# A change to a kernel

A Trainium2 kernel in Tile. Each change is traced through the code before it is run; then its result is given, and at the end why.

## The inputs

From the reference program:

~~~python
D_MODEL = 1024
BATCH = 1
SEQ = 256
DEPTH = 1
GRID_W = 64
CTX_LEN = 256
N_MOD = 6
EPS = 1e-6
MLA_HEADS = 4
MLA_Q_RANK = 256
MLA_KV_RANK = 128
MLA_NOPE = 128
MLA_ROPE = 64
MLA_V = 128
MLA_QK = MLA_NOPE + MLA_ROPE
ROPE_AXIS = MLA_ROPE // 2
ROPE_BASE = 10000.0
Q_BLOCK = 128
ML_HEADS = 4
ML_QK = 64
ML_V = 128
ML_CHUNK = 64
CONV_W = 3
FGATE_BIAS_LO = 3.0
FGATE_BIAS_HI = 6.0
MLA_COLS = MLA_Q_RANK + MLA_KV_RANK + MLA_ROPE
ML_COLS = 2 * ML_HEADS * ML_QK + 2 * ML_HEADS * ML_V + 4 * ML_HEADS
IN_COLS = MLA_COLS + ML_COLS
MIX_WIDTH = MLA_HEADS * MLA_V + ML_HEADS * ML_V
PEER_HEADS = 8
N_KEYS = 128
N_EXPERTS = N_KEYS * N_KEYS
PEER_DK = 256
PEER_DKH = PEER_DK // 2
PEER_TOPK = 16
PEER_BLOCK = 128
DEPTH_2 = 2
HEAD_DIM = 64
N_ATTN_HEADS = 8
ATTN_WIDTH = N_ATTN_HEADS * HEAD_DIM
DILATED_PATTERNS = ((128, 1), (512, 4), (2048, 16))
ROPE_THETA = 10000.0
NEG_INF = -1e30
N_DELTA_HEADS = 4
DELTA_DK = 128
DELTA_DV = 128
DELTA_K_WIDTH = N_DELTA_HEADS * DELTA_DK
def setup_inputs(seed=0):
    out = dict(first_inputs(seed))
    for name, value in second_inputs(seed + 1).items():
        if name != "x":
            out[name + "_2"] = value
    return out
def setup_inputs(seed=0):
    import zlib
    import numpy as np
    out = dict(_drawn_inputs(seed))
    spreads = {}
    factors = {'g_norm1': 8.0,
     'g_cq': 8.0,
     'g_ckv': 8.0,
     'g_qn': 8.0,
     'g_kn': 8.0,
     'b_igate': 64.0,
     'g_mlstm': 51.064,
     'g_norm2': 22.992,
     'ffn_conv_b_2': 26.751,
     'dn_norm_w_2': 8.0,
     'norm_pre_mix_2': 4.618,
     'norm_post_mix_2': 7.254,
     'norm_pre_ffn_2': 5.313,
     'norm_post_ffn_2': 7.549}
    for name, (base, spread) in spreads.items():
        noise = np.random.default_rng([zlib.crc32(name.encode()), seed]).standard_normal(out[name].shape)
        drawn = base * np.exp(spread * noise) if base else spread * noise
        out[name] = __import__('jax').numpy.asarray(drawn.astype(out[name].dtype))
    for name, factor in factors.items():
        out[name] = (out[name] * factor).astype(out[name].dtype)
    return out
~~~

## The kernel

This version passes the check below. Parts that the changes do not touch are left out, as marked.

~~~python
from contextlib import ExitStack
import numpy as np
import concourse.bass as bass
import concourse.tile as tile
from concourse import mybir
F32 = mybir.dt.float32
F32R = mybir.dt.float32r
BF = mybir.dt.bfloat16
U32 = mybir.dt.uint32
AF = mybir.ActivationFunctionType
OP = mybir.AluOpType
AX = mybir.AxisListType
PSUM = bass.MemoryType.PSUM
P = 128
D = 1024
T = 256
KD = D // P
# ... lines 18 to 20 left out
ML_H = 4
CH = 32
NB = T // CH
PH, NKEY, TOPK = 8, 128, 16
NJ1 = 48
LAG = 3
AH, HD = 8, 64
DH = 4
FF = 2816
NFF = FF // P
def consts():
    u = np.arange(P)[:, None]
    s = np.arange(P)[None, :]
    one = np.ones((P, P), np.float32)
    low = (u > s).astype(np.float32)
    upi = (u <= s).astype(np.float32)
    upp = (u < s).astype(np.float32)
    lowi = (u >= s).astype(np.float32)
    c = {}
    c["ident"] = np.eye(P, dtype=np.float32)
    seq = np.concatenate([one, one, one, low, upi, one, upp, one, one, lowi], 1)
    cb = s // CH
    pre_f = (u < CH * cb).astype(np.float32)
    loc_f = ((u >= CH * cb) & (u <= s)).astype(np.float32)
    pre_b = (u >= CH * cb + CH).astype(np.float32)
    loc_b = ((u < CH * cb + CH) & (u >= s)).astype(np.float32)
# ... lines 47 to 59 left out
    c["pm"] = np.concatenate([pm.reshape(P, -1), qm.reshape(P, -1)], 1)
    sel = np.zeros((ML_H, NB, ML_H, 2, P), np.float32)
    for h in range(ML_H):
# ... lines 63 to 65 left out
    c["sel"] = sel.reshape(ML_H * NB, ML_H * 2 * P)
    am = np.zeros((P, 2, 2, 512), np.float32)
    for blk in range(2):
        t = (np.arange(P) + blk * P)[:, None]
        k = np.arange(T)[None, :]
        am[:, 0, blk, T:] = np.where(k <= t, 0.0, NEG)
        am[:, 1, blk, T:] = np.where(k >= t, 0.0, NEG)
    c["amask"] = am.reshape(P, -1)
    half = ROPE // 4
    inv = (10000.0 ** (-np.arange(half, dtype=np.float64) * (2.0 / (2 * half))))
    tt = np.arange(T)
    rows, cols = tt // 64, tt % 64
    cos = np.zeros((P, T)); sin = np.zeros((P, T))
    perm = np.zeros((P, P), np.float32)
    for p in range(P):
        r = p % ROPE
        a = (rows if r < 2 * half else cols).astype(np.float64)
        i = r % (2 * half)
        ang = (a.astype(np.float32) * np.float32(inv[i % half])).astype(np.float64)
        cos[p] = np.cos(ang)
        sin[p] = np.sin(ang) * (-1.0 if i < half else 1.0)
        q = p + half if i < half else p - half
        perm[q, p] = 1.0
    c["rope1"] = np.concatenate([cos, sin], 1).astype(np.float32)
# ... lines 90 to 94 left out
    for p in range(P):
        i = p % HD
        ang = (tt.astype(np.float32) * np.float32(inv[i % hd2])).astype(np.float64)
# ... lines 98 to 120 left out
def host(inp):
# ... lines 122 to 131 left out
    sl = [_fm(w, np.concatenate([r(256, 448), r(384, 448)])), _fm(w, r(0, 256)),
# ... lines 133 to 143 left out
    wp = g["w_pq"][0].reshape(KD, P, 8, 256).transpose(2, 1, 0, 3)
# ... lines 145 to 169 left out
    for l in range(2):
        w = g["w_in_2"][l]
        sl = [_fm(w, c) for c in cols2]
# ... lines 173 to 198 left out
        self.hi, self.lo = hi, lo
# ... lines 200 to 203 left out
class Kern:
    def __init__(self, nc, tc, I, out, dbg=None):
        self.nc, self.tc, self.I, self.out = nc, tc, I, out
        self.dbg = dbg or {}
        self.mods = {}
        self.spool = None
    def bank(self, shape=(P, 512)):
        return self.ps.tile([P, 512], F32, tag="b", name="b")
    def mm3(self, out, L, R, start, stop):
        mm = self.nc.tensor.matmul
        mm(out, L.hi, R.hi, start=start, stop=False, skip_group_check=True)
        mm(out, L.hi, R.lo, start=False, stop=False, skip_group_check=True)
        mm(out, L.lo, R.hi, start=False, stop=stop, skip_group_check=True)
    def mm(self, out, l, r, start=True, stop=True):
        self.nc.tensor.matmul(out, l, r, start=start, stop=stop, skip_group_check=True)
    def split(self, src, shape, hi="act", lo="dve"):
# ... lines 220 to 222 left out
    def split_into(self, dst, src, hi="act", lo="dve"):
        nc = self.nc
        if hi == "act":
            nc.scalar.activation(dst.hi, src, AF.Copy)
        else:
            nc.vector.tensor_copy(dst.hi, src)
        e = nc.vector if lo == "dve" else nc.gpsimd
        e.tensor_tensor(dst.lo, src, dst.hi.bitcast(F32), op=OP.subtract)
# ... lines 231 to 233 left out
    def raw(self, src, n=2048):
        raw = self.wpool.tile([P, 2048], F32, tag="raw", name="raw", bufs=3)
        self.nc.sync.dma_start(raw[:, :n], src)
        return raw[:, :n]
    def wtile(self, n):
        pool, bufs = self.spool or (self.wpool, 2)
        h = pool.tile([P, 1024], F32R, tag="wh", name="wh", bufs=bufs)
        l = pool.tile([P, 1024], F32R, tag="wl", name="wl", bufs=bufs)
        return Split(h, l)[:, :n]
    def wsplit(self, src, n=1024, **kw):
        s = self.wtile(n)
        if len(src.shape) == 3:
            s = s.r("p (k c) -> p k c", k=src.shape[1])
        self.split_into(s, src, **kw)
        return s
    def upmm(self, w, hT, out):
        for k in range(KD):
            self.mm3(out, w[:, k], hT[k], k == 0, k == KD - 1)
        return out
    def row_sums(self, out, i, n, t):
        self.mm(out[:n, :t.shape[1]], self.pick[:, 7 - i:7 - i + n], t, start=(i == 0), stop=(i == n - 1))
    def row_cols(self, out, rows):
        n, m = rows.shape
        r = self.S([n, m], name="rc")
        self.nc.scalar.activation(r, rows, AF.Copy)
        for b in range(m // P):
            self.mm(out[:, b * n:(b + 1) * n], r[:, b * P:(b + 1) * P], self.ident[:n, :n])
    def rsqrt_steps(self, src, n, scale):
        a, t, r, q = [self.S([P, n], name="rq") for _ in range(4)]
# ... lines 263 to 284 left out
    def rsqrt_cols(self, src, n, scale):
        g = self.rsqrt_steps(src, n, scale)
        while True:
            try:
                next(g)
            except StopIteration as e:
                return e.value
    def bcast_row(self, out, col, start=True):
        self.mm(out, col.to_broadcast([P, P]), self.ident, start=start)
    def dump(self, name, ap):
        if name in self.dbg:
            if isinstance(ap, list):
                for i in range(4):
                    self.nc.sync.dma_start(self.dbg[name][:, i // 2, i % 2 * 512:(i % 2 + 1) * 512], ap[i])
            else:
                self.nc.sync.dma_start(self.dbg[name], ap)
    def S(self, shape, dt=F32, name="t"):
        n = (2 if dt == BF else 4) * int(np.prod(shape[1:]))
        c = min(c for c in self.classes if n <= c)
        return self.pool.tile(list(shape), dt, tag=f"c{c}", name=name, bufs=self.classes[c])
# ... lines 305 to 309 left out
    def build(self):
        nc, tc, I = self.nc, self.tc, self.I
        with ExitStack() as es:
            cp = self.cp = es.enter_context(tc.tile_pool(name="cp", bufs=1))
            self.vec = cp.tile(list(I["vec"].shape), F32, name="vec")
            self.ident = cp.tile([P, P], F32, name="ident")
# ... lines 316 to 319 left out
            self.half = cp.tile([P, 2], F32, name="half")
            nc.vector.memset(self.half, 0.0)
# ... lines 322 to 324 left out
            nc.vector.memset(self.half[0:64, 0:1], 1.0)
            nc.vector.memset(self.half[64:128, 1:2], 1.0)
            self.rp = es.enter_context(tc.tile_pool(name="rp", bufs=1, side="right", reuse_waits="tile"))
            self.xpool = ExitStack()
            self.x = self.xpool.enter_context(tc.tile_pool(name="xx", bufs=1, side="right")).tile([P, 2, D], F32, name="x")
            self.X = [self.x[:, b, h * 512:(h + 1) * 512] for b in range(2) for h in range(2)]
            nc.sync.dma_start(self.x, I["x"])
            self.ps = es.enter_context(tc.tile_pool(name="ps", bufs=8, space=PSUM, reuse_waits="tile"))
            self.wpool = es.enter_context(tc.tile_pool(name="wp", bufs=2, reuse_waits="tile"))
            ys = self.block1()
            acc = self.peer(ys)
            self.block2(acc)
    def R(self, shape=(P, 512), dt=F32):
        return self.rp.tile(list(shape), dt, tag="r", name="r", bufs=8)
    def block1(self):
        nc, tc, I = self.nc, self.tc, self.I
# ... lines 341 to 343 left out
        epool = early.enter_context(tc.tile_pool(name="ep", bufs=1))
        self.pool, self.classes = epool, {128: 8}
        cx = epool.tile([P, 2, D], F32, name="cx")
        nc.sync.dma_start(cx, I["ctx"])
        nc.sync.dma_start(self.ident, I["ident"])
        nc.sync.dma_start(self.vec, I["vec"])
        cc = self.S([P, KD, 2], name="cc")
        nc.sync.dma_start(cc, I["cc"])
        s2 = self.S([P, KD, 2], name="s2")
        nc.scalar.activation(s2, cc, AF.Silu)
        self.s2 = self.cp.tile([P, KD, 32], F32, name="s2p")
# ... lines 355 to 361 left out
        rs = self.rsqrt_cols(ss, 4, 1.0 / D)
        xn = []
# ... lines 364 to 370 stand in the diff
                                       op0=OP.add, op1=OP.mult)
        hT = []
        for c in range(KD):
            pt = self.bank()
            for i in range(4):
                nc.tensor.transpose(pt[:, i * P:(i + 1) * P], xn[i][:, c * P:(c + 1) * P], self.ident)
            h = Split(self.R(dt=F32R), hpool.tile([P, 512], F32R, name=f"hTl{c}"))
            h32 = epool.tile([P, 512], F32, tag="h32", name="h32", bufs=2)
# ... lines 379 to 389 stand in the diff
        early.close()
        b1 = ExitStack()
# ... lines 392 to 408 stand in the diff
        proj(sb, 1, LAT, pcq[:, T:])
        ml = {}
        def lane_in():
            wgr = self.S([P, KD, 16], name="wgr")
# ... lines 413 to 415 left out
            wg = self.split(wgr, [P, KD, 16])
            pg = self.bank()
            for k in range(KD):
                self.mm3(pg[:16], wg[:, k], hT[k], k == 0, k == KD - 1)
            gt = self.S([16, 512], name="gt")
            nc.scalar.activation(gt, pg[:16], AF.Copy)
            yield
            pt = self.bank()
            for i in range(4):
                self.mm(pt[:, i * 16:(i + 1) * 16], gt[:, i * P:(i + 1) * P], self.ident[:16, :16])
            gate = self.S([P, 4, 16], name="gate")
            nc.vector.tensor_tensor(gate, pt[:, :64].rearrange("p (a b) -> p a b", a=4),
                                    bg[:, None, :].to_broadcast([P, 4, 16]), op=OP.add)
            yield
            for si, (nm, sl) in enumerate((("k", slice(0, 512)), ("q", LAT))):
                sb = slab(2 + si)
                n = sl.stop - sl.start
                ml[nm] = []
                for f in range(2):
                    pq = self.bank()
                    proj(sb, f, sl, pq[:, :n])
# ... lines 437 to 440 left out
                    nc.scalar.activation(uv, pv, AF.Copy, scale=tap(1))
# ... lines 442 to 445 left out
                    nc.scalar.activation(u, u, AF.Silu)
                    if nm == "q":
# ... lines 448 to 469 stand in the diff
                po = self.bank()
                for f in range(2):
                    proj(sb, f, LAT, po[:, f * T:(f + 1) * T])
                    yield
                nc.scalar.activation(og[:, 2 * hf:2 * hf + 2], po.rearrange("p (f t) -> p f t", f=2), AF.Sigmoid)
            for h in range(ML_H):
                nc.vector.tensor_scalar(og[:, h], og[:, h], self.v("gml", h), None, op0=OP.mult)
            yield
        def lane():
            yield from lane_in()
# ... lines 480 to 492 stand in the diff
                kk = 2 * k2 + k
# ... lines 494 to 499 stand in the diff
        for hf in range(2):
            pb = self.bank()
            for i in range(4):
                self.bcast_row(pb[:, i * P:(i + 1) * P], mod[:, m0 + hf * 4 + i, 0:1])
            self.nc.scalar.activation(gb[hf], pb, AF.Copy)
        return gb
    def join(self, ys, row, post, out=None):
        nc = self.nc
        ss = self.S([P, 4], name="jss")
        s2 = self.S([P, 4], name="js2")
        ts = []
        for i, y in enumerate(ys):
            if post:
                self.mark = nc.scalar.activation(self.S([P, 512], name="jj"), y, AF.Square,
                                                 accum_out=ss[:, i:i + 1])
            t = self.S([P, 512], name="jt")
            nc.vector.tensor_tensor(t, y, row[i % 2], op=OP.mult)
            ts.append(t)
        self.dg = [None, None]
        def total(s, b):
            t = self.S([P, 1], name="jtt")
            nc.vector.tensor_tensor(t, s[:, 2 * b:2 * b + 1], s[:, 2 * b + 1:2 * b + 2], op=OP.add)
            return t
        def chain(b):
            if post:
                t = total(ss, b)
                yield
                rs = yield from self.rsqrt_steps(t, 1, 1.0 / D)
            for hf in range(2):
                xs = self.X[2 * b + hf]
                if post:
                    nc.vector.scalar_tensor_tensor(xs, ts[2 * b + hf], rs, xs, op0=OP.mult, op1=OP.add)
                else:
                    nc.vector.tensor_tensor(xs, ts[2 * b + hf], xs, op=OP.add)
                if out is not None:
                    nc.sync.dma_start(out[b * P:(b + 1) * P, hf * 512:(hf + 1) * 512], xs)
                else:
                    ins = nc.scalar.activation(self.S([P, 512], name="jj"), xs, AF.Square,
                                               accum_out=s2[:, 2 * b + hf:2 * b + hf + 1])
                    if not post:
                        self.mark = ins
                yield
            if out is None:
                t = total(s2, b)
                yield
                rs = yield from self.rsqrt_steps(t, 1, 1.0 / D)
                self.dg[b] = self.S([P, P], name="jdg")
                nc.scalar.activation(self.dg[b], self.ident, AF.Copy, scale=rs)
        self.lanes(chain(0), chain(1))
    def features(self, pair, scale, bias=None):
        nc = self.nc
        out = []
        for c in range(KD):
            pt = self.bank()
            o = slice(0, T)
            for b in range(2):
                self.mm(pt[:, b * P:(b + 1) * P], self.X[2 * b + c // 4][:, c % 4 * P:(c % 4 + 1) * P], self.dg[b])
            h = pair()
            out.append(h)
            if bias is None:
                nc.scalar.activation(h.hi, pt[:, o], AF.Copy, scale=scale[:, c:c + 1])
                nc.vector.scalar_tensor_tensor(h.lo, pt[:, o], scale[:, c:c + 1], h.hi.bitcast(F32),
                                               op0=OP.mult, op1=OP.subtract)
            else:
                h32 = self.S([P, T], name="h32")
                nc.scalar.activation(h.hi, pt[:, o], AF.Identity, bias=bias[:, c:c + 1], scale=scale[:, c:c + 1])
                nc.vector.tensor_scalar(h32, pt[:, o], scale[:, c:c + 1], bias[:, c:c + 1], op0=OP.mult, op1=OP.add)
                nc.vector.tensor_tensor(h.lo, h32, h.hi.bitcast(F32), op=OP.subtract)
        return out
    def peer(self, ys):
        nc, tc, I = self.nc, self.tc, self.I
        st = ExitStack()
        pool = st.enter_context(tc.tile_pool(name="pe", bufs=1, reuse_waits="tile"))
        a2 = pool.tile([P, KD], F32, name="a2")
        nc.vector.scalar_tensor_tensor(a2, self.mods[2][:, 0:8, 0], 1.0, self.v("g2", 0, 8), op0=OP.add, op1=OP.mult)
        sbq = self.raw(I["w_pq"][0]).rearrange("p (k c) -> p k c", k=KD)
        pre = self.wsplit(sbq[:, :, 0:P])
        nt = ExitStack()
        self.pool = nt.enter_context(tc.tile_pool(name="nt", bufs=1, side="right", reuse_waits="tile"))
        self.classes = {128: 20, 512: 2, 1024: 2, 2048: 7}
        self.join(ys, self.row(self.mods[1], 0, [self.S([P, 512], name="gb") for _ in range(2)]), False)
        self.dump("x1", self.x)
        hT = self.features(self.pair, a2, self.mods[1][:, 8:16, 0])
        xs = nc.dram_tensor("x_wait", [P, 2 * D], F32).ap()
        for i in range(4):
            nc.sync.dma_start(xs[:, i * 512:(i + 1) * 512], self.X[i])
        nt.close()
        self.xpool.close()
        acc = [self.bank() for _ in range(4)]
        IJW = [pool.tile([P, T], F32, name=n) for n in ("It", "Jt", "Wt", "nJt", "nWt")]
# ... lines 590 to 595 left out
        def up(j, slab, lo):
            w = self.wsplit(slab[:, (j % 2) * D:(j % 2 + 1) * D], lo=lo).r("p (k c) -> p k c", k=KD)
            return self.upmm(w, hT, self.bank()[:, :T])
        def first():
            for j in range(NJ1):
                if j % 2 == 0:
                    sb = self.raw(I["eu"][j // 2])
                pa = up(j, sb, "dve" if j % 4 == 3 else "pool")
# ... lines 604 to 609 left out
        def second():
            for hp in range(16):
                if hp == 0:
                    sb, w = sbq, pre
                else:
                    if hp % 2 == 0:
                        sb = self.raw(I["w_pq"][hp // 2]).rearrange("p (k c) -> p k c", k=KD)
# ... lines 617 to 639 left out
        K1 = lambda shape, dt: pool.tile(shape, dt, tag="k2", name="k1", bufs=6)
# ... lines 641 to 645 left out
        for t0 in range(0, T, 4):
            n, m = t0 // 32, t0 // 4 % 8
            j = NJ1 + n
            if m == 0:
                if j % 2 == 0:
                    sb = self.raw(I["eu"][j // 2])
# ... lines 652 to 659 left out
            oi = pool.tile(B, F32, tag="k2", name="ohi", bufs=6)
            oj = pool.tile(B, F32, tag="k2", name="ohj", bufs=6)
# ... lines 662 to 667 left out
            nc.scalar.activation(oj[:, 3], oj[:, 3], AF.Relu, scale=IJW[4][:, t0 + 3:t0 + 4],
                                 bias=IJW[2][:, t0 + 3:t0 + 4])
# ... lines 670 to 679 left out
        for j in range(NJ1, NKEY):
            if j in early:
                pa = early[j]
            else:
                if j % 2 == 0:
                    sb = self.raw(I["eu"][j // 2])
# ... lines 686 to 692 left out
        for j in range(NKEY):
            if j % 2 == 0:
                sb = self.raw(I["ev"][:, j * D:(j + 2) * D])
# ... lines 696 to 699 left out
            for i in range(4):
                b, hf = divmod(i, 2)
# ... lines 702 to 716 left out
    def choose(self, tp, SV, SI, IJW):
# ... lines 718 to 720 left out
        for b in range(2):
# ... lines 722 to 761 left out
            pt = self.bank()
# ... lines 763 to 769 left out
    def glanes(self, *gens):
        gens = list(gens)
        while gens:
            for g in list(gens):
                try:
                    next(g)
                except StopIteration:
                    gens.remove(g)
            yield
    def lanes(self, *gens):
        for _ in self.glanes(*gens):
            pass
    def pipe(self, units, depth=1):
        live = []
# ... lines 784 to 793 left out
    def ada(self, part, b0):
        for _ in self.ada_steps(part):
            pass
        return self.mods[part]
    def ada_steps(self, part):
        nc = self.nc
        pa = self.bank()
        for k in range(KD):
            wa = self.raw(self.I["w_ada"][part, k])
            for j in range(4):
                nc.tensor.matmul(pa[32 * j:32 * j + 32], self.s2[:, k], wa[:, j * 512:(j + 1) * 512],
                                 start=(k == 0), stop=(k == KD - 1), tile_position=(0, 32 * j),
                                 skip_group_check=True)
            yield
        rows = self.cp.tile([P, 512], F32, tag="arow", name="arow")
        nc.scalar.activation(rows, pa, AF.Copy)
        pt = self.bank()
        for q in range(4):
            nc.tensor.transpose(pt[:, q * P:(q + 1) * P], rows[:, q * P:(q + 1) * P], self.ident)
        mod = self.cp.tile([P, 16, 2], F32, name=f"mod{part}")
        pv = pt.rearrange("p (q j r) -> p j q r", q=4, j=4)
        bias = self.v("b_ada", part * 16, 16).rearrange("p (j q) -> p j q", j=4)
        mv = mod.rearrange("p (j q) c -> p j q c", j=4)
        for c in range(2):
            nc.vector.tensor_tensor(mv[:, :, :, c], pv[:, :, :, c], bias, op=OP.add)
        self.mods[part] = mod
        yield
    def decays(self, gate):
        nc, I = self.nc, self.I
        mseq = self.S([P, 14 * P], name="mseq")
        nc.sync.dma_start(mseq, I["mseq"])
        pm = self.S([P, 12 * NB], name="pm")
        nc.sync.dma_start(pm, I["pm"])
        selr = self.S([ML_H * NB, ML_H * 2 * P], name="selr")
        nc.sync.dma_start(selr, I["sel"])
        sel = self.S([ML_H * NB, ML_H, 2, P], F32R, name="sel")
        nc.vector.tensor_copy(sel.rearrange("p h b t -> p (h b t)"), selr)
        amr = self.S([P, 4, 512], name="amr")
        nc.sync.dma_start(amr, I["amask"].rearrange("p (a b) -> p a b", a=4))
        am = self.S([P, 4, 512], BF, name="am")
        nc.gpsimd.tensor_copy(am, amr)
        z = gate[:, :, 8:16]
        sh = [P, 4, 8]
        t = [self.S(sh, name="lf") for i in range(6)]
        nc.vector.scalar_tensor_tensor(t[0], z, -1.0, z, op0=OP.mult, op1=OP.min)
        nc.scalar.activation(t[1], t[0], AF.Exp)
        nc.vector.tensor_scalar(t[2], t[1], 1.0, None, op0=OP.add)
        nc.scalar.activation(t[3], t[2], AF.Ln)
        nc.vector.scalar_tensor_tensor(t[4], t[2], -1.0, t[1], op0=OP.add, op1=OP.subtract)
        nc.vector.reciprocal(t[5], t[2])
        nc.vector.tensor_tensor(t[4], t[4], t[5], op=OP.mult)
# ... lines 845 to 851 stand in the diff
        pl = self.bank()
        one = self.ones
        B3 = [P, ML_H, NB]
        fl = lambda x: x.rearrange("p h b -> p (h b)")
        for d in range(2):
            hs = slice(d * 4, d * 4 + 4)
            m1 = pm[:, d * 4 * NB:(d + 1) * 4 * NB].rearrange("p (u b) -> p u b", b=NB)
            m2 = pm[:, 8 * NB + d * 2 * NB:8 * NB + (d + 1) * 2 * NB].rearrange("p (u b) -> p u b", b=NB)
            l1 = self.S([P, 4, ML_H, NB], name="l1")
            l2 = self.S([P, 2, ML_H, NB], name="l2")
            l3 = self.S([P, 4, ML_H, NB], name="l3")
            for ub in range(4):
                nc.vector.tensor_tensor(l1[:, ub], lf[:, ub, hs, None].to_broadcast(B3),
                                        m1[:, ub, None, :].to_broadcast(B3), op=OP.mult)
                nc.vector.tensor_copy(l3[:, ub], ig[:, ub, hs, None].to_broadcast(B3))
# ... lines 867 to 872 stand in the diff
                jobs.append((l3[:, ub], self.ident, ub * P))
            if d == 0:
# ... lines 875 to 890 left out
            r[d] = self.split(pr, [ML_H * NB, 512])
            pre = mseq[:, (10 + 2 * d) * P:(11 + 2 * d) * P]
            loc = mseq[:, (11 + 2 * d) * P:(12 + 2 * d) * P]
            for blk in range(2):
                o = ((d * 2 + blk) * 2) * 4
                ubs = [0, 1] + ([2] if d == 0 and blk == 1 else []) + ([3] if d == 1 and blk == 0 else [])
                for i, ub in enumerate(ubs):
                    self.mm(pl[:, o:o + 4], one, lf[:, ub, hs], start=(i == 0), stop=False)
                self.mm(pl[:, o:o + 4], pre, lf[:, 2 + blk, hs], start=False)
# ... lines 900 to 906 stand in the diff
        hsq, hs, PTs = {}, {}, {}
        def unit(h, blk):
            b0 = (h % 2) * 64
            hd = slice(b0, b0 + 64)
            tq = slice(blk * P, (blk + 1) * P)
# ... lines 912 to 918 left out
            for d in range(2):
                Dp = self.bank()
                l = sel[:, h, blk]
                self.mm(Dp, l, r[d].hi, start=True, stop=False)
                self.mm(Dp, l, r[d].lo, start=False, stop=True)
                Dm = self.S([P, 512], name="Dm")
                nc.vector.tensor_tensor_reduce(Dm, Dp, am[:, d * 2 + blk], scale=1.0,
# ... lines 926 to 929 left out
            nc.vector.tensor_tensor(tiny[:, 2:4], tiny[:, 0:2], preloc[:, :, blk, 1, h], op=OP.subtract)
# ... lines 931 to 952 left out
            for d in range(2):
                for sc in range(4):
                    self.mm(ph[:, :T], vS[:, sc, h * P:(h + 1) * P], PT[d][:, sc], n == 0, n == 7)
                    n += 1
            t = self.R((P, 2, T))
            hsq[h], hs[h] = t[:, 0], t[:, 1]
# ... lines 959 to 976 stand in the diff
        dg = self.S([P, P], name="dg")
        nc.scalar.activation(dg, self.ident, AF.Copy, scale=col)
        pt = self.bank()
        for sc in range(n):
            self.mm(pt[:, sc * P:(sc + 1) * P], Pm[:, sc * P:(sc + 1) * P], dg)
        pv = pt[:, :n * P].rearrange("p (s t) -> p s t", s=n)
        if alt:
            nc.vector.tensor_copy(dst[:, :, tq], pv)
        else:
            nc.scalar.activation(dst[:, :, tq], pv, AF.Copy)
# ... lines 987 to 994 left out
    def mla(self, pkv, pkr, pcq, mix):
        nc, I = self.nc, self.I
# ... lines 997 to 1005 left out
        nc.scalar.activation(sq, pkv, AF.Square)
        sqq = self.S([P, 512], name="sqq")
        nc.scalar.activation(sqq, pcq, AF.Square)
        ckv = self.S([P, 512], name="ckv")
        nc.scalar.activation(ckv, pkv, AF.Copy, scale=self.v("gckv"))
        cq = self.S([P, 2, T], name="cq")
        for f in range(2):
            nc.scalar.activation(cq[:, f], pcq[:, f * T:(f + 1) * T], AF.Copy, scale=self.v("gcq", f))
        kr = self.S([P, 512], name="kr")
        nc.scalar.activation(kr, pkr, AF.Copy, scale=self.v("kn", 1))
        krsq = self.S([P, 512], name="krsq")
        nc.scalar.activation(krsq, pkr, AF.Square)
        pss = self.bank()
        for i in range(4):
            self.mm(pss[:, i:i + 1], sq[:, i * P:(i + 1) * P], self.ones[:, 0:1])
        for blk in range(2):
# ... lines 1022 to 1029 stand in the diff
        nc.vector.tensor_tensor(ckv, pb, ckv, op=OP.mult)
        pb2 = self.bank()
        for i in range(2):
            self.bcast_row(pb2[:, i * P:(i + 1) * P], rq[:, i:i + 1])
# ... lines 1034 to 1042 left out
        wk = self.wsplit(wukv[:, :512], 512)
        for h in range(MLA_H):
            pk = self.bank()
            self.mm3(pk, wk[:, h * P:(h + 1) * P], ckvS, True, True)
            k = self.S([P, 512], name="mk")
            nc.vector.tensor_scalar(k, pk, self.v("kn", 0), None, op0=OP.mult)
# ... lines 1049 to 1056 stand in the diff
        nc.scalar.activation(ssr, pssk[:, 16:20], AF.Copy)
        ssk = self.S([P, 4, 4], name="ssk")
        nc.vector.tensor_tensor(ssk, pssk[:, :16].rearrange("p (h i) -> p h i", h=4),
                                ssr[:, None, :].to_broadcast([P, 4, 4]), op=OP.add)
        rkk = self.rsqrt_cols(ssk.rearrange("p h i -> p (h i)"), 16, 1.0 / QK)
# ... lines 1062 to 1064 left out
        for f in range(6):
            if f % 2 == 0:
                wq = self.wsplit(wuq[:, :, f * P:(f + 2) * P], 512)
            pq = self.bank()
            for k in range(2):
                self.mm3(pq[:, :T], wq[:, k, (f % 2) * P:(f % 2 + 1) * P], cqS[:, k], k == 0, k == 1)
# ... lines 1071 to 1073 left out
            q = self.S([P, T], name="mq")
            qS.append(q)
            if f < 4:
# ... lines 1077 to 1086 stand in the diff
                o = pssq[:, h * 2 + blk:h * 2 + blk + 1]
                ts = slice(blk * P, (blk + 1) * P)
                self.mm(o, qsq[h][:, ts], self.ones[:, 0:1], stop=False)
                self.mm(o, qsq[4 + h // 2][:, ts], self.half[:, h % 2:h % 2 + 1], start=False)
        rqq = self.rsqrt_cols(pssq[:, :8], 8, 1.0 / QK)
        nc.vector.tensor_scalar(rqq, rqq, float(QK) ** -0.5, None, op0=OP.mult)
        yield
        wv = self.wsplit(wukv[:, 512:], 512)
        vS = self.S([P, 4, 512], name="mv")
        for i in range(4):
            pv = self.bank()
            self.mm3(pv, ckvS[:, i * P:(i + 1) * P], wv, True, True)
            nc.scalar.activation(vS[:, i], pv, AF.Copy)
        yield
        PTs, rkbs = {}, {}
        def unit(h, blk):
            hd = slice((h % 2) * 64, (h % 2) * 64 + 64)
            tq = slice(blk * P, (blk + 1) * P)
            if blk == 0:
                pb = self.bank()
                for i in range(4):
                    self.bcast_row(pb[:, i * P:(i + 1) * P], rkk[:, h * 4 + i:h * 4 + i + 1])
# ... lines 1109 to 1133 left out
        yield from self.pipe([unit(h, blk) for h in range(MLA_H) for blk in range(2)])
# ... lines 1135 to 1137 left out
    def block2(self, ys):
        nc, tc, I = self.nc, self.tc, self.I
        st = ExitStack()
        self.pool = st.enter_context(tc.tile_pool(name="b2", bufs=1, reuse_waits="tile"))
        self.classes = {128: 40, 512: 8, 1024: 46, 2048: 28, 4096: 3}
        row, post = self.gb, False
        K = self.K = {}
        for l in range(2):
            self.vec2 = self.pool.tile(list(I[f"vec2{l}"].shape), F32, tag="vec2", name="vec2", bufs=2)
            nc.sync.dma_start(self.vec2, I[f"vec2{l}"])
            ys = self.mixer(l, ys, row, post)
            row, post = self.post_row(l, 0), True
            ys = self.ffn(l, ys, row)
            row = self.post_row(l, 1)
# ... lines 1152 to 1162 left out
    def mixer(self, l, ys, row, post):
        nc, tc, I = self.nc, self.tc, self.I
        def slab(i, k=KD):
            return self.raw(I[f"wi{l}"][i]).rearrange("p (k c) -> p k c", k=k)
        sb0 = slab(0)
# ... lines 1168 to 1173 left out
        hT = self.features(lambda: self.SS([P, T], "h"), self.v2("npm", 0, 8))
        def proj(sb, f, out, w=None):
            if w is None:
                w = self.wsplit(sb[:, :, f * P:(f + 1) * P], lo="pool" if f else "dve")
            self.upmm(w, hT, out)
# ... lines 1179 to 1182 left out
        pt = self.bank()
        for b in range(2):
            self.mm(pt[:, b * 8:(b + 1) * 8], gt[:, b * P:(b + 1) * P], self.ident[:8, :8])
        gate = self.S([P, 2, 8], name="gate")
        nc.vector.tensor_copy(gate.rearrange("p b c -> p (b c)"), pt[:, :16])
        c, late, mix = [], [], [None] * 8
        zg = self.S([P, DH, T], name="zg")
        out = []
        def lane():
            for si in range(6):
                sb = slab(si) if si else sb0
                for f in range(2):
                    i = si * 2 + f
                    pq = self.bank()
                    with tc.issue_after(self.mark.ins):
                        proj(sb, f, pq[:, :T], None if i else pre)
                    u = self.S([P, T], name="u")
                    nc.scalar.activation(u, pq[:, :T], AF.Copy, scale=self.v2("dc", 36 + i))
                    for j in range(1, 4):
                        nc.vector.scalar_tensor_tensor(u[:, j:], pq[:, :T - j], self.v2("dc", 12 * (3 - j) + i),
                                                       u[:, j:], op0=OP.mult, op1=OP.add)
                    late.append(u)
                    if i >= 5:
                        with tc.issue_after(self.last_exp.ins):
                            for u in late:
                                nc.scalar.activation(u, u, AF.Silu)
                        c.extend(late)
                        late.clear()
                    yield
            for si in range(2):
                sb = slab(6 + si)
                pz = self.bank()
                for f in range(2):
                    proj(sb, f, pz[:, f * T:(f + 1) * T])
                    yield
                nc.scalar.activation(zg[:, 2 * si:2 * si + 2], pz.rearrange("p (f t) -> p f t", f=2), AF.Silu)
            nc.vector.tensor_scalar(zg, zg, self.v2("dn"), None, op0=OP.mult)
            yield from self.attn(l, hT, slab, proj, mix, out)
        self.lanes(lane(), self.delta(c, gate, zg, mix))
        for k2 in range(2, 4):
# ... lines 1223 to 1225 left out
    def project(self, l, k2, mix, out):
        sb = self.raw(self.I[f"wo{l}"][k2]).rearrange("p (k c) -> p k c", k=2)
        for k in range(2):
            w = self.wsplit(sb[:, k])
            kk = 2 * k2 + k
            for i in range(4):
                b, hf = divmod(i, 2)
                self.mm3(out[i], mix[kk][:, b * P:(b + 1) * P], w[:, hf * 512:(hf + 1) * 512], kk == 0, kk == 7)
            yield
    def attn(self, l, hT, slab, proj, mix, out):
# ... lines 1236 to 1241 left out
        for hf in range(2):
            sb = slab(12 + hf, 4)
            for k2 in range(2):
                w = self.wsplit(sb[:, 2 * k2:2 * k2 + 2])
                for b in range(2):
                    for k in range(2):
                        kk = hf * 4 + k2 * 2 + k
# ... lines 1249 to 1252 left out
        def heads(g):
            pend = None
            for si in (g, 2 + g):
                sb = slab(8 + si)
# ... lines 1257 to 1268 left out
        def unit(pr, blk):
# ... lines 1270 to 1288 left out
            pt = self.bank()
# ... lines 1290 to 1312 left out
        yield from self.pipe([unit(pr, blk) for pr in range(2) for blk in range(2)], 2)
        out.extend(self.bank() for _ in range(4))
        yield from self.glanes(self.pipe([unit(pr, blk) for pr in range(2, 4) for blk in range(2)], 2),
                               self.project(l, 0, mix, out))
        yield from self.project(l, 1, mix, out)
    def delta(self, c, gate, zg, mix):
# ... lines 1319 to 1322 left out
        W = lambda n, s=[P, 4, P]: self.S(s, name=n)
# ... lines 1324 to 1357 left out
        dec, decT = [], []
# ... lines 1359 to 1374 left out
        pss = self.bank()
# ... lines 1376 to 1380 left out
        pc = self.bank()
        self.row_cols(pc, pss[:8, :T])
        rs = self.rsqrt_cols(pc[:, :16], 16, 1.0).rearrange("p (b i) -> p b i", b=2)
        yield
        for h in range(4):
            pb = self.bank()
# ... lines 1387 to 1413 left out
        for b in range(2):
            pt = self.bank()
# ... lines 1416 to 1440 left out
        pb = self.bank()
# ... lines 1442 to 1487 left out
        R = W("dR")
# ... lines 1489 to 1510 left out
        pss = self.bank()
        for h in range(4):
            self.row_sums(pss, h, 4, sq[h // 2][:, h % 2])
        pc = self.bank()
# ... lines 1515 to 1517 left out
        for i in range(2):
            pb = self.bank()
# ... lines 1520 to 1527 left out
    def ffn(self, l, ys, row):
        nc, I = self.nc, self.I
        def slab(f):
            return self.raw(I[f"fi{l}"][f]).rearrange("p (k g c) -> p k g c", k=KD, g=2)
        sb0 = slab(0)
# ... lines 1533 to 1535 left out
        hT = self.features(lambda: self.SS([P, T], "h"), self.v2("npf", 0, 8))
        def up(f):
            sb = slab(f) if f else sb0
# ... lines 1539 to 1557 left out
        acc = []
        def down(f, a):
# ... lines 1560 to 1562 left out
            for i in range(4):
                b, hf = divmod(i, 2)
# ... lines 1565 to 1575 left out
def kernel(**inputs):
# ... lines 1577 to 1580 left out
    I = {k: nc.dram_tensor("in_" + k, v.shape, mybir.dt.from_np(v.dtype), kind="ExternalInput").ap()
# ... lines 1582 to 1587 left out
~~~

## The check

Each version is built for the chip and then run in the instruction-level simulator with its race detector on. The run must end, and the outputs must be finite and agree with the reference within bounds. A version can fail by a data race, a semaphore race, a deadlock, NaN or inf, wrong values, a read of memory that it has not written, or a refusal by the build. The simulator fills memory that was never written with NaN and refuses most reads of bytes that still belong to an earlier tile. Tile gives a tile its slot at its first write; tiles of one tag take their slots in the order in which the code first writes them, while other ready work may be reordered; a deadlock over slots is found when the kernel is built.

## Change 1, to the kernel above

~~~diff
--- before.py
+++ after.py
@@ -364,7 +364,14 @@
         for i in range(4):
             xn.append(epool.tile([P, D], F32, name=f"xn{i}"))
             nc.vector.tensor_scalar(xn[i], src[i], rs[:, i:i + 1], None, op0=OP.mult)
-        mod = self.ada(0, 16)
+        steps = self.ada_steps(0)
+        for _ in range(6):
+            next(steps)
+        sb0 = self.raw(I["w1"][0]).rearrange("p (k c) -> p k c", k=KD)
+        w0 = [self.wsplit(sb0[:, :, f * P:(f + 1) * P], lo="pool" if f else "dve") for f in range(2)]
+        for _ in steps:
+            pass
+        mod = self.mods[0]
         a1 = self.S([P, KD, 2], name="a1")
         nc.vector.scalar_tensor_tensor(a1, mod[:, 8:16], 1.0,
                                        self.v("g1", 0, 8)[:, :, None].to_broadcast([P, KD, 2]),
@@ -379,11 +386,9 @@
             for sg in range(2):
                 col = 1 - sg
                 o = slice(sg * T, (sg + 1) * T)
-                nc.scalar.activation(h.hi[:, o], pt[:, o], AF.Identity, bias=mod[:, c, col:col + 1],
+                nc.scalar.activation(h32[:, o], pt[:, o], AF.Identity, bias=mod[:, c, col:col + 1],
                                      scale=a1[:, c, col:col + 1])
-                nc.vector.tensor_scalar(h32[:, o], pt[:, o], a1[:, c, col:col + 1], mod[:, c, col:col + 1],
-                                        op0=OP.mult, op1=OP.add)
-            nc.vector.tensor_tensor(h.lo, h32, h.hi.bitcast(F32), op=OP.subtract)
+            self.split_into(h, h32, hi="dve" if c % 2 else "act")
             hT.append(h)
             if "hT" in self.dbg:
                 nc.sync.dma_start(self.dbg["hT"][:, c], h32)
@@ -392,17 +397,17 @@
         self.pool = b1.enter_context(tc.tile_pool(name="b1", bufs=1, reuse_waits="tile"))
         self.classes = {128: 28, 512: 6, 1024: 12, 2048: 16, 4096: 8, 8192: 5}
         LAT = slice(T, 512)
-        def proj(slab, f, sl, out):
-            w = self.wsplit(slab[:, :, f * P:(f + 1) * P])
+        def proj(slab, f, sl, out, w=None):
+            if w is None:
+                w = self.wsplit(slab[:, :, f * P:(f + 1) * P])
             for k in range(KD):
                 self.mm3(out, w[:, k], hT[k][:, sl], k == 0, k == KD - 1)
         def slab(i, k=KD):
             return self.raw(I["w1"][i]).rearrange("p (k c) -> p k c", k=k)
         mix = self.SS([P, 8, T], "mix")
-        sb = slab(0)
         pkv, pkr = self.bank(), self.bank()
-        proj(sb, 0, slice(0, 512), pkv)
-        proj(sb, 1, slice(0, 512), pkr)
+        proj(None, 0, slice(0, 512), pkv, w0[0])
+        proj(None, 1, slice(0, 512), pkr, w0[1])
         sb = slab(1)
         pcq = self.bank()
         proj(sb, 0, LAT, pcq[:, :T])
@@ -448,22 +453,24 @@
                         nc.vector.tensor_scalar(u, u, 0.125, None, op0=OP.mult)
                     ml[nm].append(u)
                     yield
-            vS = ml["v"] = self.S([P, 4, 512], name="vS")
-            pvs = [self.bank() for _ in range(4)]
-            for hf in range(2):
-                sb = slab(4 + hf, 4)
-                for k2 in range(2):
-                    w = self.wsplit(sb[:, 2 * k2:2 * k2 + 2])
-                    for i in range(4):
-                        for k in range(2):
-                            kk = hf * 4 + k2 * 2 + k
-                            self.mm3(pvs[i], hT[kk][:, i * P:(i + 1) * P], w[:, k], kk == 0, kk == KD - 1)
-                    yield
-            for i in range(4):
-                nc.scalar.activation(vS[:, i], pvs[i], AF.Copy)
-            yield
-            ml["dec"] = self.decays(gate)
-            yield
+            def values():
+                vS = ml["v"] = self.S([P, 4, 512], name="vS")
+                pvs = [self.bank() for _ in range(4)]
+                for hf in range(2):
+                    sb = slab(4 + hf, 4)
+                    for k2 in range(2):
+                        w = self.wsplit(sb[:, 2 * k2:2 * k2 + 2])
+                        for i in range(4):
+                            for k in range(2):
+                                kk = hf * 4 + k2 * 2 + k
+                                self.mm3(pvs[i], hT[kk][:, i * P:(i + 1) * P], w[:, k], kk == 0, kk == KD - 1)
+                        yield
+                for i in range(4):
+                    nc.scalar.activation(vS[:, i], pvs[i], AF.Copy)
+                yield
+            def forget():
+                ml["dec"] = yield from self.decays(gate)
+            yield from self.glanes(forget(), values())
             og = ml["og"] = self.S([P, ML_H, T], name="og")
             for hf in range(2):
                 sb = slab(6 + hf)
@@ -480,13 +487,15 @@
             H.close()
             late = ExitStack()
             self.lp = late.enter_context(tc.tile_pool(name="lp", bufs=1, side="right", reuse_waits="tile"))
-            yield from self.glanes(self.mlstm(ml, mix), self.ada_steps(1), self.ada_steps(2))
+            yield from self.mlstm(ml, mix, half)
             late.close()
-        self.lanes(self.mla(pkv, pkr, pcq, mix), lane())
-        self.dump("mixh", mix.hi.bitcast(F32))
-        self.dump("mixl", mix.lo.bitcast(F32))
-        ys = [self.bank() for _ in range(4)]
-        for k2 in range(4):
+        def ada():
+            for part in (1, 2):
+                for _ in self.ada_steps(part):
+                    yield
+                    yield
+        ys = []
+        def project(k2):
             sb = self.raw(I["w_out"][k2]).rearrange("p (k c) -> p k c", k=2)
             for k in range(2):
                 w = self.wsplit(sb[:, k])
@@ -494,6 +503,17 @@
                 for i in range(4):
                     b, hf = divmod(i, 2)
                     self.mm3(ys[i], mix[:, kk, b * P:(b + 1) * P], w[:, hf * 512:(hf + 1) * 512], kk == 0, kk == 7)
+                yield
+        def half():
+            ys.extend(self.bank() for _ in range(4))
+            yield from project(0)
+            yield from project(1)
+        self.lanes(self.mla(pkv, pkr, pcq, mix), lane(), ada())
+        self.dump("mixh", mix.hi.bitcast(F32))
+        self.dump("mixl", mix.lo.bitcast(F32))
+        for k2 in (2, 3):
+            for _ in project(k2):
+                pass
         b1.close()
         return ys
     def row(self, mod, m0, gb):
@@ -845,7 +865,7 @@
         nc.vector.tensor_tensor(t[3], t[3], t[4], op=OP.subtract)
         lf = self.S(sh, name="lfr")
         nc.vector.scalar_tensor_tensor(lf, z, 0.0, t[3], op0=OP.min, op1=OP.subtract)
-        self.dump("lf", lf)
+        yield
         ig = gate[:, :, 0:8]
         r = {}
         preloc = self.S([P, 2, 2, 2, ML_H], name="preloc")
@@ -867,6 +887,7 @@
             for ub in range(2):
                 nc.vector.tensor_tensor(l2[:, ub], lf[:, 2 + ub, hs, None].to_broadcast(B3),
                                         m2[:, ub, None, :].to_broadcast(B3), op=OP.mult)
+            yield
             pr = self.bank()[:ML_H * NB]
             jobs = []
             for ub in range(4):
@@ -900,7 +921,7 @@
                 self.mm(pl[:, o + 4:o + 8], loc, lf[:, 2 + blk, hs])
         nc.vector.tensor_copy(preloc.rearrange("p a b c h -> p (a b c h)"), pl[:, :32])
         return r, preloc, sel, am
-    def mlstm(self, ml, mix):
+    def mlstm(self, ml, mix, half):
         nc = self.nc
         qS, kS, vS, og = ml["q"], ml["k"], ml["v"], ml["og"]
         r, preloc, sel, am = ml["dec"]
@@ -959,18 +980,22 @@
             nc.scalar.activation(hsq[h], ph[:, :T], AF.Square)
             nc.vector.tensor_tensor(hs[h], ph[:, :T], og[:, h], op=OP.mult)
         yield from self.pipe([unit(h, blk) for h in range(ML_H) for blk in range(2)])
-        pss = self.bank()
-        for h in range(ML_H):
-            self.row_sums(pss, h, 4, hsq[h])
-        pc = self.bank()
-        self.row_cols(pc, pss[:4, :T])
-        rs = self.rsqrt_cols(pc[:, :8], 8, 1.0 / 128)
-        for h in range(ML_H):
-            pb = self.bank()
-            for b in range(2):
-                self.bcast_row(pb[:, b * P:(b + 1) * P], rs[:, b * 4 + h:b * 4 + h + 1])
-            nc.vector.tensor_tensor(hs[h], pb[:, :T], hs[h], op=OP.mult)
-            self.split_into(mix[:, 4 + h], hs[h])
+        def tail():
+            pss = self.bank()
+            for h in range(ML_H):
+                self.row_sums(pss, h, 4, hsq[h])
+            yield
+            pc = self.bank()
+            self.row_cols(pc, pss[:4, :T])
+            rs = self.rsqrt_cols(pc[:, :8], 8, 1.0 / 128)
+            yield
+            for h in range(ML_H):
+                pb = self.bank()
+                for b in range(2):
+                    self.bcast_row(pb[:, b * P:(b + 1) * P], rs[:, b * 4 + h:b * 4 + h + 1])
+                nc.vector.tensor_tensor(hs[h], pb[:, :T], hs[h], op=OP.mult)
+                self.split_into(mix[:, 4 + h], hs[h])
+        yield from self.glanes(tail(), half())
     def transpose_scaled(self, Pm, col, dst, tq, alt=False):
         nc = self.nc
         n = Pm.shape[1] // P
@@ -1022,8 +1047,10 @@
             for f in range(2):
                 self.mm(pss[:, 4 + blk:5 + blk], sqq[:, f * T + blk * P:f * T + (blk + 1) * P], self.ones[:, 0:1],
                         start=(f == 0), stop=(f == 1))
+        yield
         rk = self.rsqrt_cols(pss[:, :4], 4, 1.0 / 128)
         rq = self.rsqrt_cols(pss[:, 4:6], 2, 1.0 / 256)
+        yield
         pb = self.bank()
         for i in range(4):
             self.bcast_row(pb[:, i * P:(i + 1) * P], rk[:, i:i + 1])
@@ -1049,8 +1076,11 @@
             kS.append(k)
             sk = self.S([P, 512], name="sk")
             nc.scalar.activation(sk, pk, AF.Square)
+            if h % 2:
+                yield
             for i in range(4):
                 self.mm(pssk[:, h * 4 + i:h * 4 + i + 1], sk[:, i * P:(i + 1) * P], self.ones[:, 0:1])
+        yield
         for i in range(4):
             self.mm(pssk[:, 16 + i:17 + i], krsq[:, i * P:(i + 1) * P], self.half[:, 0:1])
         ssr = self.S([P, 4], name="ssr")
@@ -1077,10 +1107,11 @@
                 nc.vector.tensor_scalar(q, pq[:, :T], self.v("qn", 0), None, op0=OP.mult)
             else:
                 nc.vector.tensor_scalar(q, pq[:, :T], self.v("qn", 1), None, op0=OP.mult)
-            if f == 3:
+            if f % 2:
                 yield
         for f in (4, 5):
             self.rope(qS[f], T, rope, perm)
+        yield
         pssq = self.bank()
         for h in range(MLA_H):
             for blk in range(2):
~~~

### Trace

1. The hunks in order.
 - h1: six `ada_steps(0)` trips, then `sb0`/`w0` (tags raw, wh, wl), then the remaining trips.
 - h2: `h32` is written by ScalarE, then `split_into(h, h32)`.
 - h3: `proj` gains `w`; the slab 0 load moves early.
 - h4: `values()` and `forget()` interleave (four `pvs` banks, `pl`, `pr`).
 - h5/h6: `ada()` becomes a third lane; `ys` fills inside `half()`, and `project(k2)` is a generator.
 - h7/h8: `decays` becomes a generator with two yield sites, and loses a dump.
 - h9/h10: `mlstm` takes `half`; `tail()` runs beside `half()`.
 - h11 to h13: extra yields in `mla`.

2. h1. Six `next(steps)` run k=0..5. `sb0` takes one raw slot of 3, and each `wa` is used up within its own trip. `w0` makes two wh and two wl tiles, filling `bufs=2`. Is a third wtile written before they are read? Nothing printed before `proj(None, 0, ..., w0[0])` calls `wtile`. The first later call is `proj(sb, 0, LAT, ...)`, whose slot comes from `w0[0]`, already used. The shape `sb0[:, :, f*P:(f+1)*P]` is [P,8,128], as in `proj`. The loop then exhausts `steps`, so `self.mods[0] = mod` precedes `mod = self.mods[0]`. Closed.

3. h2. Both `sg` trips write 256 columns of `h32`, so all 512 are written before the split. For odd c, `nc.vector.tensor_copy(dst.hi, src)` writes F32R from SBUF; for even c, ScalarE does. `lo = src - hi` on VectorE then makes hi+lo equal `h32`. ScalarE's affine is one FMA by the Trainium skill (ScalarE: Activation LUTs), so the rounding differs only slightly. `h32` has bufs=2 and each is consumed in its own trip. Values hold.

4. h3. `pkv, pkr` are written from `w0`, and `sb = slab(1)` replaces `sb` before its use. Nothing reads the old slab 0 afterwards.

5. Rounds of `lanes(mla, lane, ada)`, counted from the printed yields.
 - Lane: gates in rounds 1 and 2; k and q in 3 to 6; glanes in 7 to 12 (its last round only meets StopIteration and still yields); og in 13 to 17; `mlstm` starts in 18.
 - mla: 1 (pss), 2 (rk, rq), 3 and 4 (h=1, h=3), 5, then f=1, 3, 5 in 6 to 8, rope in 9, pssq in 10, vS in 11, units from 12.
 - Left-out lines may add yields and shift this.

6. Banks with glanes. Could a ninth live bank be needed? Round 7: `forget` stops after `lf`; `values` first writes four `pvs`. Round 8: `forget` stops before `pr`. Round 9: `pl` and `pr` are written, `pr` is finished, and `pl` is held to round 10. Peak inside the lane is 4+1+1=6. ada holds `pa` from round 1 to 17, giving 7, and mla holds at most `pssk` between steps here, giving 8. When mla runs at round 10, `pvs`, `pl` and `pa` make 6 and `pssq` makes 7. It fits if the left-out part of `decays` opens no further bank at the same time.

7. The accumulation groups spread over yields (`pvs`, `pa`, later `ys`) each own whole bank tiles, so no `start` clears another group's bits. The Trainium skill (PSUM) says the first matmul of a group clears its bank over the quadrants written. `ada_steps` writes four quadrants of one bank at 32j, each its own region, unchanged.

8. h7/h8 class tiles. `l1` (4·4·8·4 = 512 bytes), `l2`, `l3` now live across a yield in class 512, which has 6 slots. `gate` (256 bytes, rounded up to 512) and `pm` (384) join, giving 5. d=1 writes its three after d=0's readers in code order, so no six are held. One slot remains for mla; its `dg` tiles belong to the units, from round 12, after `forget` ends in round 10. If a left-out `perm` is one such tile, the total is 6. This just fits.

9. `forget` returns through `ml["dec"] = yield from self.decays(gate)`. `glanes` ends only when both generators end, so `ml["dec"]` and `ml["v"]` exist before `mlstm` reads them. `vS` is written in four slices before the last yield of `values`.

10. h12/h13: `wk` is now held over the yield after h=1. The lane uses each `w` before it yields, one at a time, and ada uses no wtile. Peak 2, so no cycle. `sk` waits one step for its matmuls in its own class-2048 tile. `pk` is fully read before the yield. `wq` is made at even f and the yield follows odd f, so it is not held.

11. Raw slots: the lane holds one slab over yields, `half()` one, and ada one within a trip. Whether `wukv` and `wuq` occupy raw tiles is in left-out lines; if both did, ada's `wa` would be a fourth. Nothing printed shows that.

12. ada. Each step is followed by two yields, so k=0..7 fall in rounds 1,3,..15, the finish in 17, part 2 in 19 to 35. Only one `pa` is live, where the earlier code ran parts 1 and 2 side by side. `arow` is consumed before the next part. `lanes` ends after `ada`, so `self.mods[1]` and `[2]` exist for `peer`.

13. h6/h9/h10. Names: `half` is defined before `self.lanes(...)` is called, so the closure resolves. `half()` fills `ys` before `project(0)`; `project(2)` and `(3)` follow. kk runs 0..7, start at 0, stop at 7, in order. For kk 4..7, `tail()` writes `mix[:, 4 + h]` before `mlstm` ends, hence before `project(2)`.

14. The deeper question: kk 0..3 reads mla's part of `mix` inside the lane. Are those writes emitted first? mla's units start near round 12; mlstm's eight start near round 18 and loop over two directions each. Both go through `pipe`. That leaves about six rounds of lead if mla's units are no longer. The unit bodies are partly left out, so the order is likely but unproved. If it failed, unwritten `mix` would be read.

15. Banks at that point: `ys` 4, `tail` at most 2 (`pss` is copied out by `row_cols` while `pc` is written), `pa` 1 if ada is alive: 7. With mla finished this fits. `hsq`/`hs` use R tiles freed by hT, whose last readers are the og projections.

16. mla units now overlap mlstm units more than before, since mla is delayed and mlstm still starts near round 18. The class totals there cannot be formed; with one `pa` less, bank pressure partly falls.

17. Weighing: no printed line shows a certain fault. Possible faults are a slot cycle (banks or raw), then an early read of `mix`. The riskiest new access is `mix[:, kk]` for kk 0..3 in `half()`, covered by `yield from self.pipe(...)` standing before `yield from self.glanes(tail(), half())` together with mla's earlier start. The forecast is a pass, with a deadlock as the main alternative.

Verdict before the run: it passes the check (chance of passing: 73 in 100).

### Result

The version deadlocked.

~~~text
DeadlockException: Deadlock detected!
Tile wh_1215 (needed by I-1217, InstActivation from kernel.py::226) is waiting for a slot of tag 'wh' (without tag= or offset=, a tile's tag is its name) of pool 'wp' (bufs=2); all of that tag's slots are held by wh_1156, wh_1190.
Tile qsq_1093 (needed by I-1094, InstActivation from kernel.py::1102) is waiting for a slot of tag 'c1024' of pool 'b1' (bufs=12); all of that tag's slots are held by mq_1003, mq_1014, mq_1084, mq_904, mq_915, qsq_1001, qsq_1012, qsq_1082, qsq_902, qsq_913, u_681, u_746.
Tile raw_1557 (needed by I-1558, InstDMACopy from kernel.py::236) is waiting for a slot of tag 'raw' (without tag= or offset=, a tile's tag is its name) of pool 'wp' (bufs=3); all of that tag's slots are held by raw_1153, raw_1260, raw_1457.
If the tiles on a line above must be live at the same time, raise bufs= for their tag or give some of them another tag.
  line 1615, in kernel: with tile.TileContext(nc) as tc:
~~~

## Trying a fix

The trace never totals class 1024. The message's second line has tag `c1024` of pool `b1` full at 12: five `mq`, five `qsq`, two `u`. By size the `u` are the q outputs kept in `ml["q"]`, which `mlstm` reads later. `mla` needs six `mq` until its units and holds six `qsq` until the `pssq` matmuls, so 14 are wanted. `qsq_1093`, for f = 5, must be written before those matmuls can free any `qsq`. The added yields in `mla`, above all `if f % 2:`, let both `u` come first. The waits on `wh` (2 held) and `raw` (3 held) are likely consequences. A repair can end `qsq` lives sooner. Two more slots would cost 2 KiB per partition in an SBUF that the printed pools nearly fill, so each `qsq` is summed within its own trip.

~~~diff
--- before.py
+++ after.py
@@ -1093,4 +1093,5 @@
         qS = []
         qsq = []
+        pssq = self.bank()
         for f in range(6):
             if f % 2 == 0:
@@ -1108,4 +1109,9 @@
             else:
                 nc.vector.tensor_scalar(q, pq[:, :T], self.v("qn", 1), None, op0=OP.mult)
+            for h in ([f] if f < 4 else [2 * f - 8, 2 * f - 7]):
+                w1 = self.ones[:, 0:1] if f < 4 else self.half[:, h % 2:h % 2 + 1]
+                for blk in range(2):
+                    self.mm(pssq[:, h * 2 + blk:h * 2 + blk + 1], qsq[f][:, blk * P:(blk + 1) * P], w1,
+                            start=(f == 0 and blk == 0), stop=(f >= 4))
             if f % 2:
                 yield
@@ -1113,11 +1119,4 @@
             self.rope(qS[f], T, rope, perm)
         yield
-        pssq = self.bank()
-        for h in range(MLA_H):
-            for blk in range(2):
-                o = pssq[:, h * 2 + blk:h * 2 + blk + 1]
-                ts = slice(blk * P, (blk + 1) * P)
-                self.mm(o, qsq[h][:, ts], self.ones[:, 0:1], stop=False)
-                self.mm(o, qsq[4 + h // 2][:, ts], self.half[:, h % 2:h % 2 + 1], start=False)
         rqq = self.rsqrt_cols(pssq[:, :8], 8, 1.0 / QK)
         nc.vector.tensor_scalar(rqq, rqq, float(QK) ** -0.5, None, op0=OP.mult)
~~~

Each `qsq` now ends in its trip, so six `mq`, two `u` and at least one `qsq` fit in 12. Only the first matmul into `pssq` starts; it clears the bank's bits, so the other columns are overwritten once and then accumulated. The new cost is a bank held over the f yields: four `pvs`, `pl`, `pr`, `pa` and `pssq` make eight. A further bank in the left-out part of `decays`, or pressure in a later class, could still deadlock. Chance of passing: 62 in 100.

The patched version passed the check.

The run confirms that ending each `qsq` in its own trip closes the cycle; it was not run on a chip. The patch cures the fault, keeps every yield of the change and gives up one bank, which `pssq` now holds over the later `f` trips. That the `wh` and `raw` lines were consequences fits the pass. The words "above all `if f % 2:`" do not fit the message: both `u` numbers, 681 and 746, lie below that of the first `qsq`, 902, so both `u` came before the first `f` trip, and only yields before that loop could let them come first. The nearly full SBUF is an estimate over partly left-out allocations. The lines that allocate `qsq` and `u` are left out, so their sizes were inferred too.

## Why change 1 failed

The deciding rule comes from the message: tiles of one tag that must be live together have to fit its `bufs`. A slot comes free only after the tile's last use, so a write that waits for a slot can never get one if every release stands behind that write.

Before the change, the printed part of `mla` ran `f` 0 to 5 and the `pssq` reads with one yield, at `f == 3`. The reads therefore likely came before the lane's q tiles, and the class was just large enough.

On a chip. The build stops while the instructions are being ordered, so no program exists and nothing reaches a chip.

The trace in hindsight. Step 16 stopped short: "The class totals there cannot be formed" holds for the unit bodies, which are left out, but it looked only at the overlap of units and passed over the projections. There the class 1024 total can be estimated from `[P, T]` in F32 and the widths, though the allocations of `qsq` and `u` are left out. Step 8 summed class 512 alone.

Step 5 had q within rounds 3 to 6 and f = 1, 3, 5 in rounds 6 to 8, enough to see the overlap, but never asked which tiles each lane kept over those yields. Its rounds for `f` were likely too early: the tile numbers put the first `f` trip after both q tiles, so left-out lines of `mla` likely hold a further yield.

Step 10's "Peak 2, so no cycle" is not where the fault lay, for the patched version passed with the same two `wh` slots. Step 17 named "banks or raw" as the possible cycle, while the patched version passed with the banks and the `raw` slots as they were. It passed with the early `mix` read of step 14 in place too, so that order held.

To carry over. When yields are added to a generator run in lanes with others, add up for every size-class tag the tiles each lane keeps across those yields, at the new round order, and compare each sum with that class's `bufs`, not only the tags the diff writes.
